# A change to a kernel

A Trainium2 kernel in Tile. Each change is traced through the code before it is run; then its result is given, and at the end why.

## The inputs

From the reference program:

~~~python
D_MODEL = 2048
BATCH = 1
SEQ = 256
DEPTH = 1
D_MIX = D_MODEL
D_LRU = D_MIX // 2
D_SC = D_MIX - D_LRU
N_LRU_HEADS = 8
LRU_HEAD_DIM = D_LRU // N_LRU_HEADS
N_SC_HEADS = 8
LRU_CONV_WIDTH = 4
SC_CONV_WIDTH = 3
LRU_C = 8.0
D_FF = 5632
FFN_RESIDUAL_SCALE = 0.5
NORM_EPS = 1e-6
D_IN_PROJ = 2 * D_LRU + 3 * D_SC
kernel_name = "hawk_shortconv_macaron_hybrid"
_drawn_inputs = setup_inputs
def setup_inputs(seed: int = 0) -> dict:
    key = jax.random.key(seed)
    ks = jax.random.split(key, 32)
    f32 = jnp.float32
    def normal(k, shape, fan_in):
        return jax.random.normal(k, shape, f32) * (fan_in ** -0.5)
    def gain(k, shape):
        return 1.0 + 0.02 * jax.random.normal(k, shape, f32)
    def small(k, shape):
        return 0.01 * jax.random.normal(k, shape, f32)
    L = DEPTH
    a0 = jax.random.uniform(ks[13], (L, D_LRU), f32, 0.9, 0.999) ** (1.0 / LRU_C)
    lru_lambda = jnp.log(a0) - jnp.log1p(-a0)
    return {
        "x": jax.random.normal(ks[0], (BATCH, SEQ, D_MODEL), f32),
        "ffn1_norm": gain(ks[1], (L, D_MODEL)),
        "ffn1_w_gate": normal(ks[2], (L, D_MODEL, D_FF), D_MODEL),
        "ffn1_w_up": normal(ks[3], (L, D_MODEL, D_FF), D_MODEL),
        "ffn1_w_down": normal(ks[4], (L, D_FF, D_MODEL), D_FF),
        "mix_norm": gain(ks[5], (L, D_MODEL)),
        "w_in": normal(ks[6], (L, D_MODEL, D_IN_PROJ), D_MODEL),
        "lru_conv_w": normal(ks[7], (L, LRU_CONV_WIDTH, D_LRU), LRU_CONV_WIDTH),
        "lru_conv_b": small(ks[8], (L, D_LRU)),
        "lru_w_a": normal(ks[9], (L, N_LRU_HEADS, LRU_HEAD_DIM, LRU_HEAD_DIM), LRU_HEAD_DIM),
        "lru_b_a": small(ks[10], (L, N_LRU_HEADS, LRU_HEAD_DIM)),
        "lru_w_i": normal(ks[11], (L, N_LRU_HEADS, LRU_HEAD_DIM, LRU_HEAD_DIM), LRU_HEAD_DIM),
        "lru_b_i": small(ks[12], (L, N_LRU_HEADS, LRU_HEAD_DIM)),
        "lru_lambda": lru_lambda,
        "sc_conv_w": normal(ks[14], (L, SC_CONV_WIDTH, D_SC), SC_CONV_WIDTH),
        "lru_out_norm": gain(ks[15], (L, D_LRU)),
        "sc_out_norm": gain(ks[16], (L, D_SC)),
        "w_out": normal(ks[17], (L, D_MIX, D_MODEL), D_MIX),
        "ffn2_norm": gain(ks[18], (L, D_MODEL)),
        "ffn2_w_gate": normal(ks[19], (L, D_MODEL, D_FF), D_MODEL),
        "ffn2_w_up": normal(ks[20], (L, D_MODEL, D_FF), D_MODEL),
        "ffn2_w_down": normal(ks[21], (L, D_FF, D_MODEL), D_FF),
        "final_norm": gain(ks[22], (D_MODEL,)),
    }
def setup_inputs(seed=0):
    import zlib
    import numpy as np
    out = dict(_drawn_inputs(seed))
    spreads = {}
    factors = {'ffn1_norm': 4.861,
     'lru_b_a': 49.762,
     'lru_b_i': 30.866,
     'lru_out_norm': 109.378,
     'sc_out_norm': 110.947,
     'ffn2_norm': 27.404,
     'final_norm': 22.639}
    for name, (base, spread) in spreads.items():
        noise = np.random.default_rng([zlib.crc32(name.encode()), seed]).standard_normal(out[name].shape)
        drawn = base * np.exp(spread * noise) if base else spread * noise
        out[name] = __import__('jax').numpy.asarray(drawn.astype(out[name].dtype))
    for name, factor in factors.items():
        out[name] = (out[name] * factor).astype(out[name].dtype)
    return out
~~~

## The kernel

This version passes the check below.

~~~python
import math
from collections import deque
from contextlib import ExitStack
import concourse.bass as bass
import concourse.tile as tile
from concourse import mybir
from concourse._compat import with_exitstack
from concourse.masks import make_identity
F32 = mybir.dt.float32
F32R = mybir.dt.float32r
AF = mybir.ActivationFunctionType
ALU = mybir.AluOpType
AX = mybir.AxisListType
P = 128
D = 2048
S = 256
FF = 5632
NT = S // P
KD = D // P
KF = FF // P
CW = 512
NC_D = D // CW
UK = 4
NH = 8
EPS = 1e-6
SQRT_FLOOR = 2.0**-114
class Engine:
    pinned = False
    def __init__(self, tc, engine):
        self.tc, self.engine = tc, engine
    def __getattr__(self, name):
        def call(*args, **kwargs):
            ins = getattr(self.engine, name)(*args, **kwargs)
            return self.tc.keep_in_program_order(ins) if Engine.pinned else ins
        return call
@with_exitstack
def hybrid_block(ctx: ExitStack, tc: tile.TileContext, a: dict, out: bass.AP):
    nc = tc.nc
    Engine.pinned = False
    dve, act, pe = (Engine(tc, e) for e in (nc.vector, nc.scalar, nc.tensor))
    x = a["x"][0]
    out = out[0]
    pending = deque()
    owed = [0.0]
    def defer(cost, fn):
        pending.append((cost, fn))
    def flush():
        while pending:
            pending.popleft()[1]()
    def pump(budget):
        owed[0] = min(owed[0], 0.0) + budget
        while pending and owed[0] > 0:
            cost, fn = pending.popleft()
            fn()
            owed[0] -= cost
    const = ctx.enter_context(tc.tile_pool(name="const", bufs=1))
    raws = ctx.enter_context(tc.tile_pool(name="raws", bufs=3))
    splits = ctx.enter_context(tc.tile_pool(name="splits", bufs=2))
    bigs = ctx.enter_context(tc.tile_pool(name="bigs", bufs=10))
    work = ctx.enter_context(tc.tile_pool(name="work", bufs=2))
    psum = ctx.enter_context(tc.tile_pool(name="psum", bufs=8, space=bass.MemoryType.PSUM))
    def bank(name):
        return psum.tile([P, 512], F32, tag="ps", name=name)
    def f32(ap):
        return ap.bitcast(F32)
    xres = const.tile([P, NT, D], F32, name="xres")
    def load_x(c):
        cs = slice(c * CW, (c + 1) * CW)
        nc.sync.dma_start(xres[:, :, cs], x[:, cs].rearrange("(t p) d -> p t d", p=P))
    ident = const.tile([P, P], F32, name="ident")
    make_identity(nc, ident)
    ones = const.tile([P, P], F32, name="ones")
    dve.memset(ones, 1.0)
    vec = {}
    def load_vectors(group, name, engine):
        n = sum(g[2] for g in group)
        rows = const.tile([n, P], F32, name=f"rows_{name}")
        cols = const.tile([P, n], F32, name=f"cols_{name}")
        at = 0
        for key, ap, k in group:
            engine.dma_start(rows[at : at + k, :], ap.rearrange("(r p) -> r p", p=P))
            vec[key] = cols[:, at : at + k]
            at += k
        def turn():
            pv = bank(f"pv_{name}")
            pe.transpose(pv[:, :n], rows, ident[:n, :n])
            dve.tensor_copy(cols, pv[:, :n])
        return turn
    first_turn = load_vectors([("ffn1_norm", a["ffn1_norm"][0], 16)], "first", nc.sync)
    load_x(0)
    first_turn()
    turns = [
        load_vectors(
            [
                ("mix_norm", a["mix_norm"][0], 16),
                ("ffn2_norm", a["ffn2_norm"][0], 16),
                ("lru_lambda", a["lru_lambda"][0], 8),
                ("lru_conv_b", a["lru_conv_b"][0], 8),
                ("lru_b_a", a["lru_b_a"][0].rearrange("h d -> (h d)"), 8),
                ("lru_b_i", a["lru_b_i"][0].rearrange("h d -> (h d)"), 8),
                ("lru_out_norm", a["lru_out_norm"][0], 8),
                ("sc_out_norm", a["sc_out_norm"][0], 8),
            ],
            "many",
            nc.gpsimd,
        ),
        load_vectors(
            [
                ("lru_conv_w", a["lru_conv_w"][0].rearrange("k d -> (k d)"), 32),
                ("sc_conv_w", a["sc_conv_w"][0].rearrange("k d -> (k d)"), 24),
            ],
            "conv",
            nc.gpsimd,
        ),
    ]
    def big(name):
        return bigs.tile([P, UK, 2 * S], F32R, tag="big", name=name)
    extra = []
    turn_of = {"raw": 0, "split": 0, "hold": False}
    def load(src, name, pieces=((0, UK),), loaded=None, kept=False):
        if kept is None and extra and not turn_of["hold"]:
            turn_of["raw"] += 1
            kept = turn_of["raw"] % 5 > 2
        if kept:
            raw = extra[0].tile([P, UK, CW], F32, tag="kept", name=f"raw_{name}", bufs=2)
        else:
            raw = raws.tile([P, UK, CW], F32, tag="raw", name=f"raw_{name}")
        for i, e in pieces:
            nc.sync.dma_start(raw[:, i:e, :], src[i * P : e * P].rearrange("(j p) c -> p j c", p=P))
            if loaded:
                loaded(i)
        return raw
    def parts_of(raw, name, pieces=((0, 2), (2, UK)), split=None):
        pool, bufs = splits, 2
        if extra:
            turn_of["split"] += 1
            if turn_of["split"] % 3 == 0:
                pool, bufs = extra[0], 1
        hi = pool.tile([P, UK, CW], F32R, tag="hi", name=f"hi_{name}", bufs=bufs)
        lo = pool.tile([P, UK, CW], F32R, tag="lo", name=f"lo_{name}", bufs=bufs)
        for i, e in pieces:
            if split:
                split(i)
            act.copy(hi[:, i:e, :], raw[:, i:e, :])
            if split:
                dve.tensor_tensor(lo[:, i:e, :], raw[:, i:e, :], f32(hi[:, i:e, :]), op=ALU.subtract)
        if not split:
            dve.tensor_tensor(lo, raw, f32(hi), op=ALU.subtract)
        return [(hi[:, j, :], lo[:, j, :]) for j in range(UK)]
    def unit(src, name):
        return parts_of(load(src, name, kept=None), name)
    def stationary(tile, t):
        return [(tile[:, j, t * P : (t + 1) * P], tile[:, j, S + t * P : S + (t + 1) * P]) for j in range(UK)]
    def multiply(targets, blk, apart=False):
        more = dict(skip_group_check=True) if apart else {}
        for ps, st, begin, _ in targets:
            for j in range(UK):
                pe.matmul(ps, st[j][0], blk[j][0], start=begin and j == 0, stop=False, **more)
                pe.matmul(ps, st[j][1], blk[j][0], start=False, stop=False, **more)
        for ps, st, _, end in targets:
            for j in range(UK):
                pe.matmul(ps, st[j][0], blk[j][1], start=False, stop=end and j == UK - 1, **more)
    class Norm:
        def __init__(self, name, gain):
            self.name, self.gain = name, gain
            self.xT = [None] * (KD // UK)
            self.ss = work.tile([P, NT, NC_D], F32, tag="ss", name=f"ss_{name}")
        def squares(self, c):
            for t in range(NT):
                junk = work.tile([P, CW], F32, tag="junk", name=f"junk_{self.name}_{c}_{t}", bufs=1)
                act.activation(
                    junk, xres[:, t, c * CW : (c + 1) * CW], AF.Square, accum_out=self.ss[:, t, c : c + 1]
                )
        def turn(self, ks):
            for k in ks:
                pt = bank(f"pt_{self.name}_{k}")[:, :S]
                for t in range(NT):
                    pe.transpose(pt[:, t * P : (t + 1) * P], xres[:, t, k * P : (k + 1) * P], ident)
                g = self.gain[:, k : k + 1]
                if k % UK == 0:
                    self.xT[k // UK] = big(f"xT_{self.name}_{k // UK}")
                xT = self.xT[k // UK][:, k % UK, :]
                hi, lo = xT[:, :S], xT[:, S:]
                act.activation(hi, pt, AF.Copy, scale=g)
                dve.scalar_tensor_tensor(lo, pt, g, f32(hi), op0=ALU.mult, op1=ALU.subtract)
        def later(self, c):
            defer(1.6, lambda: self.turn(range(4 * c, 4 * c + 4)))
            defer(0.1, lambda: self.squares(c))
        def factor(self):
            tot = work.tile([P, NT], F32, tag="tot", name=f"tot_{self.name}")
            dve.reduce_sum(tot, self.ss, axis=AX.X)
            self.r = inv_sqrt(tot, D, self.name)
        def rows(self):
            pb = bank(f"pb_{self.name}")
            for t in range(NT):
                dg = work.tile([P, P], F32, tag="diag", name=f"diag_{self.name}_{t}", bufs=1)
                dve.tensor_scalar(dg, ident, self.r[:, t : t + 1], None, op0=ALU.mult)
                pe.matmul(pb[:, t * P : (t + 1) * P], ones, dg, start=True, stop=True)
            self.bc = work.tile([P, S], F32, tag="bc", name=f"bc_{self.name}")
            dve.tensor_copy(self.bc, pb[:, :S])
    def inv_sqrt(tot, n, name, w=NT):
        def t(tag):
            return work.tile([P, w], F32, tag=f"{tag}{w}", name=f"{tag}_{name}")
        v, s, y, q, r = (t(tag) for tag in "vsyqr")
        dve.tensor_scalar(v, tot, 1.0 / n, EPS, op0=ALU.mult, op1=ALU.add)
        act.activation(s, v, AF.Sqrt)
        dve.reciprocal(y, s)
        dve.tensor_tensor(q, y, y, op=ALU.mult)
        dve.tensor_tensor(q, q, v, op=ALU.mult)
        dve.tensor_scalar(q, q, -0.5, 1.5, op0=ALU.mult, op1=ALU.add)
        dve.tensor_tensor(r, y, q, op=ALU.mult)
        return r
    def columns(w, c0, xT, name):
        ps = [bank(f"ps_{name}_{f}") for f in range(4)]
        for u in range(KD // UK):
            blk = unit(w[u * UK * P : (u + 1) * UK * P, c0 : c0 + CW], f"{name}_{u}")
            for j in range(UK):
                hi, lo = blk[j]
                x = xT[u][:, j, :]
                for f in range(4):
                    fs = slice(f * P, (f + 1) * P)
                    begin, end = u == 0 and j == 0, u == KD // UK - 1 and j == UK - 1
                    pe.matmul(ps[f], hi[:, fs], x, start=begin, stop=False)
                    pe.matmul(ps[f][:, :S], lo[:, fs], x[:, :S], start=False, stop=end)
            pump(1.5)
        return ps
    def product(w, c, us, y, name, stagger=False, between=None):
        ps = [bank(f"ps_{name}_{t}") for t in range(NT)]
        cs = slice(c * CW, (c + 1) * CW)
        late = []
        for i, u in enumerate(us):
            blk = unit(w[u * UK * P : (u + 1) * UK * P, cs], f"{name}_{u}")
            begin, end = i == 0, i == len(us) - 1
            if stagger and i >= len(us) - 2:
                late.append((u, blk, begin, end))
            else:
                multiply([(ps[t], stationary(y(u), t), begin, end) for t in range(NT)], blk)
            if between:
                between(i)
            pump(1.5)
        for t in range(NT):
            for u, blk, begin, end in late:
                multiply([(ps[t], stationary(y(u), t), begin, end)], blk)
        return ps
    def seven_of(x0, x1, v, spare, parts):
        a11, a12, a21, a22 = v[0, 0], v[0, 1], v[1, 0], v[1, 1]
        dve.tensor_tensor(spare, a21, a22, op=ALU.add)
        dve.tensor_tensor(a21, a11, a21, op=ALU.subtract)
        dve.tensor_tensor(a11, spare, a11, op=ALU.subtract)
        dve.tensor_tensor(a12, a12, a11, op=ALU.subtract)
        sf = {0: stationary(x0, 0), 1: stationary(x1, 0), 3: stationary(x1, 1)}
        for (i, q), (hi, lo) in zip(((4, spare), (5, a11), (6, a21), (2, a12)), parts):
            act.copy(hi, q)
            dve.tensor_tensor(lo, q, f32(hi), op=ALU.subtract)
            sf[i] = [(hi[:, j, :], lo[:, j, :]) for j in range(UK)]
        return sf
    def quad(tile):
        return tile.rearrange("p (j c) -> p j c", j=UK)
    def seven(w, rows, c0, sf, xs, name, keep, between=None):
        a, c, e, d = (bank(f"ps_{name}_{n}") for n in "aced")
        def get(u, n, kept=False):
            src = w[u * UK * P : (u + 1) * UK * P, c0 + n * CW : c0 + (n + 1) * CW]
            return load(src, f"{name}_{u}{n}", kept=kept)
        (r0, r1), two = rows, len(xs) > 1
        w11, w12 = get(r0, 0, True), get(r0, 1, True)
        b2, w22 = get(xs[0][0], 1), get(r1, 1)
        b3 = get(xs[1][0], 1) if two else None
        a2, w21 = get(xs[0][0], 0), get(r1, 0)
        a3 = get(xs[1][0], 0) if two else None
        def snap(ps, n):
            s = keep(f"{n}_{name}")
            act.copy(s, ps)
            return s
        def product_of(i, raw, ps, begin=False, end=True):
            multiply([(ps, sf[i], begin, end)], parts_of(raw, f"{name}_p{i}"), True)
        def usual(i, raw, n, *targets):
            blk = parts_of(raw, f"{name}_x{i}{n}")
            multiply([(ps, stationary(xs[i][1], t), b, z) for ps, t, b, z in targets], blk, True)
        product_of(0, w11, a, True)
        s1 = snap(a, "s1")
        dve.tensor_tensor(w11, w12, w11, op=ALU.subtract)
        product_of(4, w11, c, True)
        s5 = snap(c, "s5")
        usual(0, b2, 1, (e, 1, True, not two), (c, 0, False, False))
        dve.tensor_tensor(w11, w22, w11, op=ALU.subtract)
        product_of(5, w11, a)
        u2 = snap(a, "u2")
        if between:
            between()
        if two:
            usual(1, b3, 1, (e, 1, False, True), (c, 0, False, False))
        dve.tensor_tensor(w12, w22, w12, op=ALU.subtract)
        product_of(6, w12, a)
        u3 = snap(a, "u3")
        product_of(2, w22, c)
        usual(0, a2, 0, (d, 0, True, False), (a, 1, False, False))
        dve.tensor_tensor(w11, w21, w11, op=ALU.subtract)
        product_of(3, w11, a, end=not two)
        if two:
            usual(1, a3, 0, (a, 1, False, True), (d, 0, False, False))
        product_of(1, w21, d)
        dve.tensor_tensor(u3, u3, s5, op=ALU.add)
        dve.tensor_tensor(u3, e, u3, op=ALU.add)
        dve.tensor_tensor(u2, c, u2, op=ALU.add)
        dve.tensor_tensor(s1, d, s1, op=ALU.add)
        return {(1, 1): u3, (0, 1): u2, (1, 0): a, (0, 0): s1}
    def ffn(tag, norm, after, opening=None):
        with tc.tile_pool(name=f"ffn{tag}", bufs=1) as fp:
            extra.append(fp)
            turn_of["hold"] = True
            wg, wu, wd = (a[f"ffn{tag}_w_{s}"][0] for s in ("gate", "up", "down"))
            def keep(name, dt=F32):
                return fp.tile([P, CW], dt, tag="keep", name=name, bufs=13)
            hidden = {}
            turned = {}
            waiting = []
            def turn_hidden(u, t, h, again):
                if u not in hidden:
                    hidden[u] = big(f"h{tag}_{u}")
                pt = bank(f"ph{tag}_{u}_{t}")
                for j in range(UK):
                    pe.transpose(pt[:, j * P : (j + 1) * P], h[:, j * P : (j + 1) * P], ident)
                pt = pt.rearrange("p (j c) -> p j c", j=UK)
                hi = hidden[u][:, :, t * P : (t + 1) * P]
                lo = hidden[u][:, :, S + t * P : S + (t + 1) * P]
                act.copy(hi, pt)
                dve.tensor_tensor(lo, pt, f32(hi), op=ALU.subtract)
                if again:
                    act.copy(quad(h), pt)
                    turned[u, t] = quad(h)
            def settle():
                while waiting:
                    turn_hidden(*waiting.pop(0))
            if opening:
                Engine.pinned = True
                pg = opening(wg)
                Engine.pinned = False
                flush()
            else:
                pg = product(wg, 0, range(4), norm.xT.__getitem__, f"g{tag}_0")
                flush()
            norm.factor()
            norm.rows()
            sg = [keep(f"sg{tag}_0_{t}") for t in range(NT)]
            for t in range(NT):
                act.activation(sg[t], pg[t], AF.Silu, scale=norm.r[:, t : t + 1])
            vs = [fp.tile([P, UK, 2, S], F32, tag="kept", name=f"v{tag}_{i}", bufs=2) for i in range(2)]
            vs = [vs[u // 2][:, :, u % 2, :] for u in range(4)]
            bcs = norm.bc.unsqueeze(1).to_broadcast([P, UK, S])
            xs = []
            for u in range(4):
                x = f32(norm.xT[u])
                dve.tensor_tensor(vs[u], x[:, :, :S], x[:, :, S:], op=ALU.add)
                dve.tensor_tensor(vs[u], vs[u], bcs, op=ALU.mult)
                xs.append(big(f"x{tag}_{u}"))
                act.copy(xs[u][:, :, :S], vs[u])
                dve.tensor_tensor(xs[u][:, :, S:], vs[u], f32(xs[u][:, :, :S]), op=ALU.subtract)
                if u == 1:
                    pair = [big(f"xs{tag}_{i}") for i in range(2)]
                    sf = seven_of(
                        xs[0], xs[1], {(t, i): vs[i][:, :, t * P : (t + 1) * P] for t in range(NT) for i in range(2)},
                        quad(keep(f"spare{tag}")),
                        [(b[:, :, o : o + P], b[:, :, o + P : o + S]) for b in pair for o in (0, S)],
                    )
            xs = list(enumerate(xs))[2:]
            pu = product(wu, 0, range(4), norm.xT.__getitem__, f"u{tag}_0")
            for t in range(NT):
                dve.scalar_tensor_tensor(sg[t], pu[t], norm.r[:, t : t + 1], sg[t], op0=ALU.mult, op1=ALU.mult)
                waiting.append((0, t, sg[t], False))
            turn_of["hold"] = False
            if tag == 1:
                prepare()
            def down(last):
                us = sorted(set(hidden) | {w[0] for w in waiting})
                def update(c, t, ps):
                    xr = xres[:, t, c * CW : (c + 1) * CW]
                    Engine.pinned = last and tag == 2 and c == NC_D - 1
                    dve.scalar_tensor_tensor(xr, ps, 0.5, xr, op0=ALU.mult, op1=ALU.add)
                    if last:
                        after(c, t)
                for c in (0, 3):
                    end = last and tag == 2 and c == NC_D - 1
                    ps = product(
                        wd, c, us, hidden.get, f"d{tag}_{us[0]}_{c}", end, (lambda i: settle()) if c == 0 else None
                    )
                    for t in range(NT):
                        update(c, t, ps[t])
                    if c == 0:
                        m, n = us[-2:]
                        sh = seven_of(
                            hidden[m], hidden[n], {(t, i): turned[u, t] for t in range(NT) for i, u in ((0, m), (1, n))},
                            quad(keep(f"hspare{tag}_{m}")),
                            [[quad(keep(f"hs{tag}_{m}_{i}_{z}", F32R)) for z in range(2)] for i in range(4)],
                        )
                        q = seven(wd, (m, n), CW, sh, [(u, hidden[u]) for u in us[:-2]], f"d{tag}_{m}", keep)
                        for c1 in (1, 2):
                            for t in range(NT):
                                update(c1, t, q[t, c1 - 1])
                hidden.clear()
                turned.clear()
            for s in range(5):
                c0 = CW + 2 * s * CW
                g = seven(wg, (0, 1), c0, sf, xs, f"g{tag}_{s}", keep, settle)
                for q in ((1, 1), (0, 1), (1, 0), (0, 0)):
                    if q == (1, 0):
                        z = keep(f"z{tag}_{s}")
                        act.activation(z, g[q], AF.Silu)
                        g[q] = z
                    else:
                        act.activation(g[q], g[q], AF.Silu)
                h = seven(wu, (0, 1), c0, sf, xs, f"u{tag}_{s}", keep)
                for t, n in ((1, 1), (0, 1), (1, 0), (0, 0)):
                    dve.tensor_tensor(g[t, n], h[t, n], g[t, n], op=ALU.mult)
                    waiting.append((1 + 2 * s + n, t, g[t, n], s % 2 == 0))
                if s % 2 == 0:
                    down(s == 4)
            extra.clear()
    def small(name):
        return const.tile([P, NH], F32, name=name)
    sp2, hba, hbi = small("sp2"), small("hba"), small("hbi")
    def prepare():
        for t in turns:
            t()
        lam = vec["lru_lambda"]
        m, e, den, sr, s2, pl = (small(f"lam_{n}") for n in ("abs", "exp", "den", "s", "s2", "poly"))
        act.activation(m, lam, AF.Abs)
        act.activation(e, m, AF.Exp, scale=-1.0)
        dve.tensor_scalar(den, e, 2.0, None, op0=ALU.add)
        dve.reciprocal(den, den)
        dve.tensor_tensor(sr, e, den, op=ALU.mult)
        dve.tensor_tensor(s2, sr, sr, op=ALU.mult)
        dve.tensor_scalar(pl, s2, 2.0 / 17, 2.0 / 15, op0=ALU.mult, op1=ALU.add)
        for d in (13, 11, 9, 7, 5, 3, 1):
            dve.tensor_tensor(pl, pl, s2, op=ALU.mult)
            dve.tensor_scalar(pl, pl, 2.0 / d, None, op0=ALU.add)
        dve.tensor_tensor(pl, pl, sr, op=ALU.mult)
        dve.tensor_scalar(sp2, lam, -1.0, 0.0, op0=ALU.mult, op1=ALU.max)
        dve.tensor_tensor(sp2, sp2, pl, op=ALU.add)
        dve.tensor_scalar(sp2, sp2, 2.0, None, op0=ALU.mult)
        dve.tensor_scalar(hba, vec["lru_b_a"], 0.5, None, op0=ALU.mult)
        dve.tensor_scalar(hbi, vec["lru_b_i"], 0.5, None, op0=ALU.mult)
    n1 = Norm("n1", vec["ffn1_norm"])
    def opening(wg):
        ps = [bank(f"ps_g1_0_{t}") for t in range(NT)]
        for u in range(KD // UK):
            src = wg[u * UK * P : (u + 1) * UK * P, :CW]
            if u == 0:
                pieces = ((0, 1), (1, 2), (2, 4))
                raw = load(src, "g1_0_0", pieces, lambda i: load_x(1) if i == 1 else None)
                blk = parts_of(raw, "g1_0_0", pieces, lambda i: n1.turn((i,) if i < 2 else (2, 3)))
            else:
                blk = unit(src, f"g1_0_{u}")
            for j in range(UK):
                begin, end = u == 0 and j == 0, u == KD // UK - 1 and j == UK - 1
                for t in range(NT):
                    yh, yl = stationary(n1.xT[u], t)[j]
                    pe.matmul(ps[t], yh, blk[j][0], start=begin, stop=False)
                    pe.matmul(ps[t], yl, blk[j][0], start=False, stop=False)
                    pe.matmul(ps[t], yh, blk[j][1], start=False, stop=end)
                if j == (u > 0) and u + 1 < NC_D:
                    if u:
                        load_x(u + 1)
                        n1.squares(u - 1)
                    n1.turn(range(4 * u + 4, 4 * u + 8))
                elif j == 2 and u + 1 == NC_D:
                    n1.squares(u - 1)
                    n1.squares(u)
        return ps
    held = {}
    def to_mixer(c, t):
        if t == 0:
            if c == 0:
                held["nm"] = Norm("nm", vec["mix_norm"])
        else:
            held["nm"].later(c)
    ffn(1, n1, to_mixer, opening)
    nm = held["nm"]
    with tc.tile_pool(name="mixer", bufs=1) as mp, tc.tile_pool(name="mixw", bufs=2) as mw:
        wgate = {}
        def gate_weights(key, src):
            raw = raws.tile([P, NH, P], F32, tag="raw", name=f"rawgate_{key}")
            nc.sync.dma_start(raw, src.rearrange("h i j -> i h j"))
            both = bigs.tile([P, 2, NH, P], F32R, tag="big", name=f"gate_{key}")
            hi, lo = both[:, 0], both[:, 1]
            act.copy(hi, raw)
            dve.tensor_tensor(lo, raw, f32(hi), op=ALU.subtract)
            wgate[key] = (hi, lo)
        yT = []
        acc = mp.tile([P, 2, S], F32, name="acc")
        bc2 = mp.tile([P, S], F32, name="bc2")
        w_in = a["w_in"][0]
        cw, scw = vec["lru_conv_w"], vec["sc_conv_w"]
        zx, gv, hs, vs, ds, ts, cc, ys, xcs = ({} for _ in range(9))
        def tmp(tag, name, w=S, dt=F32, bufs=2):
            return mw.tile([P, w], dt, tag=tag, name=f"{tag}_{name}", bufs=bufs)
        def halves(ps, name):
            b = tmp("half", name, bufs=4)
            act.copy(b, ps[:, S:])
            return b
        def conv_lru(q):
            z = zx.pop(q)
            xc = tmp("xc", q, bufs=3)
            act.activation(
                xc, z[:, :S], AF.Identity, scale=cw[:, q : q + 1], bias=vec["lru_conv_b"][:, q : q + 1]
            )
            for kk in range(1, 4):
                w1 = cw[:, 8 * kk + q : 8 * kk + q + 1]
                dve.scalar_tensor_tensor(xc, z[:, kk : kk + S], w1, xc, op0=ALU.mult, op1=ALU.add)
            xcs[q] = xc
        def gates(q):
            xc = xcs.pop(q)
            xs = tmp("xs", q, 2 * S, F32R)
            act.copy(xs[:, :S], xc)
            dve.tensor_tensor(xs[:, S:], xc, f32(xs[:, :S]), op=ALU.subtract)
            th = {}
            for g, hb in (("a", hba), ("i", hbi)):
                hi, lo = wgate[g]
                pg = bank(f"pgate_{g}_{q}")
                pe.matmul(pg[:, :S], hi[:, q, :], xs[:, :S], start=True, stop=False)
                pe.matmul(pg[:, :S], hi[:, q, :], xs[:, S:], start=False, stop=False)
                pe.matmul(pg[:, :S], lo[:, q, :], xs[:, :S], start=False, stop=True)
                th[g] = tmp(f"th{g}", q, bufs=1)
                act.activation(th[g], pg[:, :S], AF.Tanh, bias=hb[:, q : q + 1], scale=0.5)
            T = hs[q]
            sp = sp2[:, q : q + 1]
            act.activation(T, th["a"], AF.Tanh, bias=sp, scale=sp)
            v = vs[q // 4][:, (q % 4) * S : (q % 4 + 1) * S]
            dve.scalar_tensor_tensor(v, th["i"], 1.0, xc, op0=ALU.add, op1=ALU.mult)
        def roots(half):
            T = ts[half]
            d = tmp("d", half, 4 * S, bufs=1)
            dve.tensor_scalar(d, T, 1.0, None, op0=ALU.add)
            dve.tensor_scalar(T, T, SQRT_FLOOR, None, op0=ALU.max)
            act.activation(T, T, AF.Sqrt)
            ds[half] = d
        def inverse(q):
            d = ds[q // 4][:, (q % 4) * S : (q % 4 + 1) * S]
            dve.reciprocal(d, d)
        def drive(half):
            T, v, d = ts[half], vs[half], ds[half]
            dve.tensor_tensor(v, v, d, op=ALU.mult)
            dve.tensor_tensor(v, v, T, op=ALU.mult)
            dve.tensor_scalar(d, d, 2.0, -1.0, op0=ALU.mult, op1=ALU.add)
        def scan(q):
            o = slice((q % 4) * S, (q % 4 + 1) * S)
            d, v = ds[q // 4][:, o], vs[q // 4][:, o]
            dve.tensor_tensor_scan(hs[q], d, v, 0.0, op0=ALU.mult, op1=ALU.add)
        def finish(y, k, gain, grp, first):
            sq = tmp("ysq", k)
            act.activation(sq, y, AF.Square)
            ac = acc[:, grp, :]
            if first:
                dve.tensor_copy(ac, sq)
            else:
                dve.tensor_tensor(ac, ac, sq, op=ALU.add)
            hi, lo = yT[k // UK][:, k % UK, :S], yT[k // UK][:, k % UK, S:]
            act.activation(hi, y, AF.Copy, scale=gain)
            dve.scalar_tensor_tensor(lo, y, gain, f32(hi), op0=ALU.mult, op1=ALU.subtract)
        def gelu(q):
            g = gv.pop(q)
            g2 = tmp("g2", q)
            act.activation(g2, g, AF.Square)
            act.activation(g2, g2, AF.Copy, scale=0.044715, bias=1.0)
            dve.tensor_tensor(g2, g2, g, op=ALU.mult)
            act.activation(g2, g2, AF.Tanh, scale=math.sqrt(2.0 / math.pi))
            dve.scalar_tensor_tensor(g2, g2, 1.0, g, op0=ALU.add, op1=ALU.mult)
            dve.scalar_tensor_tensor(g2, g2, 0.5, hs.pop(q), op0=ALU.mult, op1=ALU.mult)
            finish(g2, q, vec["lru_out_norm"][:, q : q + 1], 0, q == 0)
        def conv_short(q):
            z = cc.pop(q)
            dve.tensor_tensor(z[:, 2:], z[:, 2:], bc2, op=ALU.mult)
            y = tmp("y", q, bufs=8)
            act.activation(y, z[:, :S], AF.Copy, scale=scw[:, q : q + 1])
            for kk in range(1, 3):
                w1 = scw[:, 8 * kk + q : 8 * kk + q + 1]
                dve.scalar_tensor_tensor(y, z[:, kk : kk + S], w1, y, op0=ALU.mult, op1=ALU.add)
            dve.tensor_tensor(y, y, bc, op=ALU.mult)
            ys[q] = y
        def lru_x(ps, half):
            qs = range(4 * half, 4 * half + 4)
            for f, q in enumerate(qs):
                z = tmp("zx", q, S + 3, bufs=4)
                nc.gpsimd.memset(z[:, :3], 0.0)
                b = halves(ps[f], f"x{q}")
                dve.tensor_tensor(b, ps[f][:, :S], b, op=ALU.add)
                dve.tensor_tensor(z[:, 3:], b, bc, op=ALU.mult)
                zx[q] = z
            ts[half] = tmp("T", half, 4 * S)
            vs[half] = tmp("v", half, 4 * S, bufs=1)
            for q in qs:
                hs[q] = ts[half][:, (q % 4) * S : (q % 4 + 1) * S]
                defer(1.2, lambda q=q: conv_lru(q))
                defer(0.8, lambda q=q: gates(q))
            defer(1.2, lambda: roots(half))
            for q in qs:
                defer(1.7, lambda q=q: inverse(q))
            defer(2.8, lambda: drive(half))
            for q in qs:
                defer(0.6, lambda q=q: scan(q))
        def lru_gate(ps, half):
            for f in range(4):
                q = 4 * half + f
                g = tmp("g", q, bufs=4)
                b = halves(ps[f], f"g{q}")
                dve.tensor_tensor(g, ps[f][:, :S], b, op=ALU.add)
                dve.tensor_tensor(g, g, bc, op=ALU.mult)
                gv[q] = g
                defer(1.9, lambda q=q: gelu(q))
        def sc_c(ps, half):
            for f in range(4):
                q = 4 * half + f
                c = tmp("cc", q, S + 2, bufs=5)
                nc.gpsimd.memset(c[:, :2], 0.0)
                act.copy(c[:, 2:], ps[f][:, S:])
                dve.tensor_tensor(c[:, 2:], ps[f][:, :S], c[:, 2:], op=ALU.add)
                cc[q] = c
        def sc_x(ps, half):
            for f in range(4):
                q = 4 * half + f
                c = cc[q][:, 2:]
                b = halves(ps[f], f"sx{q}")
                dve.tensor_tensor(b, ps[f][:, :S], b, op=ALU.add)
                dve.tensor_tensor(c, b, c, op=ALU.mult)
                defer(1.5, lambda q=q: conv_short(q))
        def sc_b(ps, half):
            if any(4 * half + f not in ys for f in range(4)):
                flush()
            for f in range(4):
                q = 4 * half + f
                y = ys.pop(q)
                b = halves(ps[f], f"b{q}")
                dve.tensor_tensor(b, ps[f][:, :S], b, op=ALU.add)
                dve.tensor_tensor(y, b, y, op=ALU.mult)
                defer(0.8, lambda q=q, y=y: finish(y, NH + q, vec["sc_out_norm"][:, q : q + 1], 1, q == 0))
        order = [
            (lru_x, 0, 0), (lru_x, 0, 1), (sc_c, 3, 0), (lru_gate, 1, 0), (sc_x, 4, 0),
            (lru_gate, 1, 1), (sc_c, 3, 1), (sc_x, 4, 1), (sc_b, 2, 0), (sc_b, 2, 1),
        ]
        for i, (use, part, half) in enumerate(order):
            ps = columns(w_in, part * (D // 2) + half * CW, nm.xT, f"in_{part}_{half}")
            if i == 0:
                flush()
                nm.factor()
                nm.rows()
                bc = nm.bc
                dve.tensor_tensor(bc2, bc, bc, op=ALU.mult)
                gate_weights("a", a["lru_w_a"][0])
                gate_weights("i", a["lru_w_i"][0])
                yT += [big(f"yT_{u}") for u in range(KD // UK)]
            use(ps, half)
        n2 = Norm("n2", vec["ffn2_norm"])
        w_out = a["w_out"][0]
        rs = []
        for c in range(NC_D):
            cs = slice(c * CW, (c + 1) * CW)
            for g in range(2):
                if c == 0 and g == 1:
                    flush()
                ps = product(w_out, c, (2 * g, 2 * g + 1), yT.__getitem__, f"o{c}_{g}")
                if c == 0:
                    pst = bank(f"pst_{g}")
                    for t in range(NT):
                        pe.matmul(
                            pst[:, t : t + 1], acc[:, g, t * P : (t + 1) * P], ones[:, :1], start=True, stop=True
                        )
                    tot = work.tile([P, NT], F32, tag="tot", name=f"tot_y{g}")
                    dve.tensor_copy(tot, pst[:, :NT])
                    rs.append(inv_sqrt(tot, D // 2, f"y{g}"))
                for t in range(NT):
                    xr = xres[:, t, cs]
                    dve.scalar_tensor_tensor(xr, ps[t], rs[g][:, t : t + 1], xr, op0=ALU.mult, op1=ALU.add)
            n2.later(c)
    fss = const.tile([P, NT, NC_D], F32, name="fss")
    ov = out.rearrange("(t p) d -> p t d", p=P)
    def last(c, t):
        if c == 0 and t == 0:
            held["fin"] = bigs.tile([P, D], F32, tag="big", name="fin")
            nc.scalar.dma_start(held["fin"], a["final_norm"].partition_broadcast(P))
        fin = held["fin"]
        cs = slice(c * CW, (c + 1) * CW)
        xr = xres[:, t, cs]
        part = fss[:, t, c : c + 1]
        junk = work.tile([P, CW], F32, tag="junk", name=f"junk_f_{c}_{t}", bufs=1)
        act.activation(junk, xr, AF.Square, accum_out=part)
        def single(tag):
            return work.tile([P, 1], F32, tag=tag, name=f"{tag}_{t}")
        if c < NC_D - 1:
            dve.scalar_tensor_tensor(xr, xr, -0.5, fin[:, cs], op0=ALU.mult, op1=ALU.mult)
            if c == NC_D - 2:
                pre = held[t] = single("pre")
                dve.reduce_sum(pre, fss[:, t, : c + 1], axis=AX.X)
                dve.tensor_scalar(pre, pre, 1.0 / D, EPS, op0=ALU.mult, op1=ALU.add)
                if t == 0:
                    lastgain = fin[:, D - CW :]
                    dve.tensor_scalar(lastgain, lastgain, -0.5, None, op0=ALU.mult)
                act.activation(single("root"), pre, AF.Sqrt)
            return
        v, y, q, r = (single(f"f{n}") for n in "vyqr")
        act.activation(y, part, AF.Sqrt, bias=held[t], scale=1.0 / D)
        dve.reciprocal(y, y)
        dve.scalar_tensor_tensor(v, part, 1.0 / D, held[t], op0=ALU.mult, op1=ALU.add)
        dve.scalar_tensor_tensor(q, v, y, y, op0=ALU.mult, op1=ALU.mult)
        dve.scalar_tensor_tensor(r, q, -3.0, y, op0=ALU.add, op1=ALU.mult)
        for engine, begin, end in ((act, 0, 256), (dve, 1536, 2048), (act, 256, 768), (dve, 768, 1536)):
            o = slice(begin, end)
            xo = xres[:, t, o]
            if begin == D - CW:
                dve.scalar_tensor_tensor(xo, xo, r, fin[:, o], op0=ALU.mult, op1=ALU.mult)
            elif engine is act:
                act.activation(xo, xo, AF.Copy, scale=r)
            else:
                dve.tensor_scalar(xo, xo, r, None, op0=ALU.mult)
            nc.sync.dma_start(ov[:, t, o], xo)
    ffn(2, n2, last)
_INS = [
    "x", "ffn1_norm", "ffn1_w_gate", "ffn1_w_up", "ffn1_w_down", "mix_norm", "w_in",
    "lru_conv_w", "lru_conv_b", "lru_w_a", "lru_b_a", "lru_w_i", "lru_b_i", "lru_lambda",
    "sc_conv_w", "lru_out_norm", "sc_out_norm", "w_out",
    "ffn2_norm", "ffn2_w_gate", "ffn2_w_up", "ffn2_w_down", "final_norm",
]
def kernel(**inputs):
    import numpy as _np
    import concourse.bacc as _bacc
    import concourse.tile as _tile
    from concourse import mybir as _mybir
    from concourse.bass_utils import run_bass_kernel_spmd as _run
    nc = _bacc.Bacc("TRN2", target_bir_lowering=False, num_devices=1, dynamic_dma_scratch_size=2048)
    arrays, args = {}, {}
    for name in _INS:
        v = _np.ascontiguousarray(inputs[name])
        arrays[f"in_{name}_dram"] = v
        args[name] = nc.dram_tensor(
            f"in_{name}_dram", v.shape, _mybir.dt.from_np(v.dtype), kind="ExternalInput"
        ).ap()
    o = nc.dram_tensor("out_0_dram", (1, S, D), F32, kind="ExternalOutput").ap()
    with _tile.TileContext(nc) as tc:
        hybrid_block(tc, args, o)
    r = _run(nc, [arrays], core_ids=[0])
    return r.results[0]["out_0_dram"]
~~~

## The check

Each version is built for the chip and then run in the instruction-level simulator with its race detector on. The run must end, and the outputs must be finite and agree with the reference within bounds. A version can fail by a data race, a semaphore race, a deadlock, NaN or inf, wrong values, a read of memory that it has not written, or a refusal by the build. The simulator fills memory that was never written with NaN and refuses most reads of bytes that still belong to an earlier tile. Tile gives a tile its slot at its first write; tiles of one tag take their slots in the order in which the code first writes them, while other ready work may be reordered; a deadlock over slots is found when the kernel is built. The race detector takes semaphore waits and drains, with what follows from them, as order. Queue order serves between TensorE's matmuls and transposes, except in the row-tile case below; on another engine it does not order a compute instruction's write after an earlier compute instruction's read, whatever the distance. It also counts as data races, when nothing orders them, two engines on one PSUM bank and 32-partition quadrant, reads included; two matmuls from different row tiles of one tiling mode into one bank and quadrant; and two Pool instructions in which different Q7 cores both read or both write the same 16 partitions, the cores being counted from each operand's start partition. A wait on an engine's compute instruction covers its earlier compute instructions. Most reads of SBUF or PSUM bytes last written under another tensor's name are refused, padding included.

## Change 1, to the kernel above

~~~diff
--- before.py
+++ after.py
@@ -256,10 +256,10 @@
         return sf
     def quad(tile):
         return tile.rearrange("p (j c) -> p j c", j=UK)
-    def seven(w, rows, c0, sf, xs, name, keep, between=None):
+    def seven(w, rows, cols, sf, xs, name, keep, done, between=None):
         a, c, e, d = (bank(f"ps_{name}_{n}") for n in "aced")
         def get(u, n, kept=False):
-            src = w[u * UK * P : (u + 1) * UK * P, c0 + n * CW : c0 + (n + 1) * CW]
+            src = w[u * UK * P : (u + 1) * UK * P, cols[n] : cols[n] + CW]
             return load(src, f"{name}_{u}{n}", kept=kept)
         (r0, r1), two = rows, len(xs) > 1
         w11, w12 = get(r0, 0, True), get(r0, 1, True)
@@ -282,29 +282,28 @@
         product_of(4, w11, c, True)
         s5 = snap(c, "s5")
         usual(0, b2, 1, (e, 1, True, not two), (c, 0, False, False))
+        if between:
+            between()
         dve.tensor_tensor(w11, w22, w11, op=ALU.subtract)
         product_of(5, w11, a)
         u2 = snap(a, "u2")
-        if between:
-            between()
         if two:
             usual(1, b3, 1, (e, 1, False, True), (c, 0, False, False))
         dve.tensor_tensor(w12, w22, w12, op=ALU.subtract)
         product_of(6, w12, a)
         u3 = snap(a, "u3")
+        done(1, 1, e, [u3, s5])
         product_of(2, w22, c)
+        done(0, 1, c, [u2])
         usual(0, a2, 0, (d, 0, True, False), (a, 1, False, False))
         dve.tensor_tensor(w11, w21, w11, op=ALU.subtract)
         product_of(3, w11, a, end=not two)
         if two:
             usual(1, a3, 0, (a, 1, False, True), (d, 0, False, False))
+        done(1, 0, a, [])
         product_of(1, w21, d)
-        dve.tensor_tensor(u3, u3, s5, op=ALU.add)
-        dve.tensor_tensor(u3, e, u3, op=ALU.add)
-        dve.tensor_tensor(u2, c, u2, op=ALU.add)
-        dve.tensor_tensor(s1, d, s1, op=ALU.add)
-        return {(1, 1): u3, (0, 1): u2, (1, 0): a, (0, 0): s1}
-    def ffn(tag, norm, after, opening=None):
+        done(0, 0, d, [s1])
+    def ffn(tag, norm, after, opening=False):
         with tc.tile_pool(name=f"ffn{tag}", bufs=1) as fp:
             extra.append(fp)
             turn_of["hold"] = True
@@ -331,24 +330,11 @@
             def settle():
                 while waiting:
                     turn_hidden(*waiting.pop(0))
-            if opening:
-                Engine.pinned = True
-                pg = opening(wg)
-                Engine.pinned = False
-                flush()
-            else:
-                pg = product(wg, 0, range(4), norm.xT.__getitem__, f"g{tag}_0")
-                flush()
-            norm.factor()
-            norm.rows()
-            sg = [keep(f"sg{tag}_0_{t}") for t in range(NT)]
-            for t in range(NT):
-                act.activation(sg[t], pg[t], AF.Silu, scale=norm.r[:, t : t + 1])
             vs = [fp.tile([P, UK, 2, S], F32, tag="kept", name=f"v{tag}_{i}", bufs=2) for i in range(2)]
             vs = [vs[u // 2][:, :, u % 2, :] for u in range(4)]
-            bcs = norm.bc.unsqueeze(1).to_broadcast([P, UK, S])
-            xs = []
-            for u in range(4):
+            xs, sf = [], {}
+            def normalise(u):
+                bcs = norm.bc.unsqueeze(1).to_broadcast([P, UK, S])
                 x = f32(norm.xT[u])
                 dve.tensor_tensor(vs[u], x[:, :, :S], x[:, :, S:], op=ALU.add)
                 dve.tensor_tensor(vs[u], vs[u], bcs, op=ALU.mult)
@@ -357,61 +343,119 @@
                 dve.tensor_tensor(xs[u][:, :, S:], vs[u], f32(xs[u][:, :, :S]), op=ALU.subtract)
                 if u == 1:
                     pair = [big(f"xs{tag}_{i}") for i in range(2)]
-                    sf = seven_of(
-                        xs[0], xs[1], {(t, i): vs[i][:, :, t * P : (t + 1) * P] for t in range(NT) for i in range(2)},
-                        quad(keep(f"spare{tag}")),
-                        [(b[:, :, o : o + P], b[:, :, o + P : o + S]) for b in pair for o in (0, S)],
+                    sf.update(
+                        seven_of(
+                            xs[0], xs[1],
+                            {(t, i): vs[i][:, :, t * P : (t + 1) * P] for t in range(NT) for i in range(2)},
+                            quad(keep(f"spare{tag}")),
+                            [(b[:, :, o : o + P], b[:, :, o + P : o + S]) for b in pair for o in (0, S)],
+                        )
                     )
+            ps = {(m, t): bank(f"ps_{m}{tag}_0_{t}") for m in "gu" for t in range(NT)}
+            Engine.pinned = opening
+            for u in range(KD // UK):
+                for m, w in (("g", wg), ("u", wu)):
+                    n = f"{m}{tag}_0_{u}"
+                    src = w[u * UK * P : (u + 1) * UK * P, :CW]
+                    if opening and (u, m) == (0, "g"):
+                        pieces = ((0, 1), (1, 2), (2, 4))
+                        raw = load(src, n, pieces, lambda i: load_x(1) if i == 1 else None)
+                        blk = parts_of(raw, n, pieces, lambda i: norm.turn((i,) if i < 2 else (2, 3)))
+                        for j in range(UK):
+                            for t in range(NT):
+                                yh, yl = stationary(norm.xT[u], t)[j]
+                                pe.matmul(ps[m, t], yh, blk[j][0], start=j == 0, stop=False)
+                                pe.matmul(ps[m, t], yl, blk[j][0], start=False, stop=False)
+                                pe.matmul(ps[m, t], yh, blk[j][1], start=False, stop=False)
+                        continue
+                    raw = load(src, n)
+                    if opening and u < 2 and m == "u":
+                        load_x(u + 2)
+                    blk = parts_of(raw, n, ((0, 2), (2, 4)), (lambda i: None) if opening else None)
+                    if opening and u < 3 and m == "u":
+                        norm.turn(range(4 * u + 4, 4 * u + 8))
+                        if u == 0:
+                            norm.squares(0)
+                        norm.squares(u + 1)
+                    multiply([(ps[m, t], stationary(norm.xT[u], t), u == 0, u == 3) for t in range(NT)], blk)
+                    pump(1.5)
+                    if (u, m) == (1, "u"):
+                        Engine.pinned = False
+                        flush()
+                    elif (u, m) == (2, "u") and opening or (u, m) == (2, "g") and not opening:
+                        norm.factor()
+                    elif (u, m) == (3, "g") and opening or (u, m) == (2, "u"):
+                        norm.rows()
+                        normalise(0)
+                    if u == 3:
+                        for k in range(len(xs), len(xs) + 2):
+                            if k < 4:
+                                normalise(k)
+            for k in range(len(xs), 4):
+                normalise(k)
             xs = list(enumerate(xs))[2:]
-            pu = product(wu, 0, range(4), norm.xT.__getitem__, f"u{tag}_0")
             for t in range(NT):
-                dve.scalar_tensor_tensor(sg[t], pu[t], norm.r[:, t : t + 1], sg[t], op0=ALU.mult, op1=ALU.mult)
-                waiting.append((0, t, sg[t], False))
+                sg = keep(f"sg{tag}_0_{t}")
+                act.activation(sg, ps["g", t], AF.Silu, scale=norm.r[:, t : t + 1])
+                dve.scalar_tensor_tensor(sg, ps["u", t], norm.r[:, t : t + 1], sg, op0=ALU.mult, op1=ALU.mult)
+                waiting.append((0, t, sg, False))
             turn_of["hold"] = False
             if tag == 1:
                 prepare()
             def down(last):
                 us = sorted(set(hidden) | {w[0] for w in waiting})
-                def update(c, t, ps):
+                m, n = us[-2:]
+                def update(c, t, *parts):
                     xr = xres[:, t, c * CW : (c + 1) * CW]
-                    Engine.pinned = last and tag == 2 and c == NC_D - 1
-                    dve.scalar_tensor_tensor(xr, ps, 0.5, xr, op0=ALU.mult, op1=ALU.add)
+                    for p in parts:
+                        dve.scalar_tensor_tensor(xr, p, 0.5, xr, op0=ALU.mult, op1=ALU.add)
                     if last:
                         after(c, t)
                 for c in (0, 3):
                     end = last and tag == 2 and c == NC_D - 1
                     ps = product(
-                        wd, c, us, hidden.get, f"d{tag}_{us[0]}_{c}", end, (lambda i: settle()) if c == 0 else None
+                        wd, c, us[:-2] + [n, m], hidden.get, f"d{tag}_{m}_{c}", end,
+                        (lambda i: settle()) if c == 0 else None,
                     )
+                    Engine.pinned = end
                     for t in range(NT):
                         update(c, t, ps[t])
                     if c == 0:
-                        m, n = us[-2:]
                         sh = seven_of(
                             hidden[m], hidden[n], {(t, i): turned[u, t] for t in range(NT) for i, u in ((0, m), (1, n))},
                             quad(keep(f"hspare{tag}_{m}")),
                             [[quad(keep(f"hs{tag}_{m}_{i}_{z}", F32R)) for z in range(2)] for i in range(4)],
                         )
-                        q = seven(wd, (m, n), CW, sh, [(u, hidden[u]) for u in us[:-2]], f"d{tag}_{m}", keep)
-                        for c1 in (1, 2):
-                            for t in range(NT):
-                                update(c1, t, q[t, c1 - 1])
+                        got = {}
+                        def add(t, b, ps, tiles):
+                            got[t, b] = [ps] + tiles
+                            if (0, b) in got and (1, b) in got:
+                                for i in range(NT):
+                                    update(2 - b, i, *got[i, b])
+                        seven(wd, (m, n), (2 * CW, CW), sh, [(u, hidden[u]) for u in us[:-2]], f"d{tag}_{m}", keep, add)
                 hidden.clear()
                 turned.clear()
             for s in range(5):
-                c0 = CW + 2 * s * CW
-                g = seven(wg, (0, 1), c0, sf, xs, f"g{tag}_{s}", keep, settle)
-                for q in ((1, 1), (0, 1), (1, 0), (0, 0)):
-                    if q == (1, 0):
-                        z = keep(f"z{tag}_{s}")
-                        act.activation(z, g[q], AF.Silu)
-                        g[q] = z
-                    else:
-                        act.activation(g[q], g[q], AF.Silu)
-                h = seven(wu, (0, 1), c0, sf, xs, f"u{tag}_{s}", keep)
-                for t, n in ((1, 1), (0, 1), (1, 0), (0, 0)):
-                    dve.tensor_tensor(g[t, n], h[t, n], g[t, n], op=ALU.mult)
-                    waiting.append((1 + 2 * s + n, t, g[t, n], s % 2 == 0))
+                cs = (CW + 2 * s * CW, 2 * CW + 2 * s * CW)
+                sg = {}
+                def total(ps, tiles):
+                    for p in tiles[1:]:
+                        dve.tensor_tensor(tiles[0], tiles[0], p, op=ALU.add)
+                    if not tiles:
+                        return ps
+                    dve.tensor_tensor(tiles[0], ps, tiles[0], op=ALU.add)
+                    return tiles[0]
+                def gate(t, n, ps, tiles):
+                    g = total(ps, tiles)
+                    sg[t, n] = tiles[0] if tiles else keep(f"z{tag}_{s}")
+                    act.activation(sg[t, n], g, AF.Silu)
+                def up(t, n, ps, tiles):
+                    dve.tensor_tensor(sg[t, n], total(ps, tiles), sg[t, n], op=ALU.mult)
+                    if (t, n) == (1, 0):
+                        settle()
+                    waiting.append((1 + 2 * s + n, t, sg[t, n], s % 2 == 0))
+                seven(wg, (0, 1), cs, sf, xs, f"g{tag}_{s}", keep, gate, settle)
+                seven(wu, (0, 1), cs, sf, xs, f"u{tag}_{s}", keep, up)
                 if s % 2 == 0:
                     down(s == 4)
             extra.clear()
@@ -440,32 +484,6 @@
         dve.tensor_scalar(hba, vec["lru_b_a"], 0.5, None, op0=ALU.mult)
         dve.tensor_scalar(hbi, vec["lru_b_i"], 0.5, None, op0=ALU.mult)
     n1 = Norm("n1", vec["ffn1_norm"])
-    def opening(wg):
-        ps = [bank(f"ps_g1_0_{t}") for t in range(NT)]
-        for u in range(KD // UK):
-            src = wg[u * UK * P : (u + 1) * UK * P, :CW]
-            if u == 0:
-                pieces = ((0, 1), (1, 2), (2, 4))
-                raw = load(src, "g1_0_0", pieces, lambda i: load_x(1) if i == 1 else None)
-                blk = parts_of(raw, "g1_0_0", pieces, lambda i: n1.turn((i,) if i < 2 else (2, 3)))
-            else:
-                blk = unit(src, f"g1_0_{u}")
-            for j in range(UK):
-                begin, end = u == 0 and j == 0, u == KD // UK - 1 and j == UK - 1
-                for t in range(NT):
-                    yh, yl = stationary(n1.xT[u], t)[j]
-                    pe.matmul(ps[t], yh, blk[j][0], start=begin, stop=False)
-                    pe.matmul(ps[t], yl, blk[j][0], start=False, stop=False)
-                    pe.matmul(ps[t], yh, blk[j][1], start=False, stop=end)
-                if j == (u > 0) and u + 1 < NC_D:
-                    if u:
-                        load_x(u + 1)
-                        n1.squares(u - 1)
-                    n1.turn(range(4 * u + 4, 4 * u + 8))
-                elif j == 2 and u + 1 == NC_D:
-                    n1.squares(u - 1)
-                    n1.squares(u)
-        return ps
     held = {}
     def to_mixer(c, t):
         if t == 0:
@@ -473,7 +491,7 @@
                 held["nm"] = Norm("nm", vec["mix_norm"])
         else:
             held["nm"].later(c)
-    ffn(1, n1, to_mixer, opening)
+    ffn(1, n1, to_mixer, True)
     nm = held["nm"]
     with tc.tile_pool(name="mixer", bufs=1) as mp, tc.tile_pool(name="mixw", bufs=2) as mw:
         wgate = {}
~~~

### Trace

**Step 1. The hunks.**
- `seven`: takes `cols` instead of `c0`, a `done` callback, and `between` moved ahead of `product_of(5, …)`. It touches banks a, c, e, d, keep tiles s1, s5, u2, u3, and raw slices.
- `ffn` head: `opening` becomes a flag; the two separate products become one loop over u and m with four banks `ps[m, t]`. `normalise(u)` holds the former `vs`/`xs` work (tags "kept", "big", "keep").
- `down`: unit order `us[:-2] + [n, m]`, `update` with several parts, `add` collecting quadrants, columns `(2*CW, CW)`.
- The five-trip loop: `gate` and `up` callbacks, and an extra `settle()` in `up`.
- `opening(wg)` removed; the call passes `True`.

**Step 2. Does each `done` see a finished sum?** `done(1, 1, e, [u3, s5])` follows the last write of e: `usual(1, b3, 1, (e, 1, False, True), …)`, or `(e, 1, True, not two)` when there is only one extra unit. c receives product 4, two usual terms and `product_of(2, w22, c)`, then `done(0, 1, c, [u2])`. a gets product 3 and the usual terms before `done(1, 0, a, [])`; d ends with `product_of(1, w21, d)`. The removed tail gave u3+s5+e, c+u2, a, d+s1. `total` adds `tiles[1:]` into `tiles[0]`, then the bank, giving the same four sums. s1, s5, u2 and u3 are written by `snap` under those names before each callback.

**Step 3. Opening loop: is every operand there first?**
- (0,g): `load_x(0)` came before; the split callback runs `norm.turn` for k = 0, 1, then 2–3, filling `xT[0]`. Each bank opens with `start=j == 0` on its first matmul only.
- (0,u): `load_x(2)` is issued; `norm.turn(range(4, 8))` reads column block 1, loaded by the callback at piece start 1. Squares 0 and 1 run. `multiply` starts the u banks with `u == 0`.
- (1,u): `load_x(3)`, turn 8–11 over block 2, squares 2, then pinning ends.
- (2,u): turn 12–15, squares 3, then `factor()`.
- (3,g): `rows()`, `normalise(0)`, then the `u == 3` loop `range(1, 3)`; (3,u): `range(3, 5)` with `k < 4`, so 3 only.

All four columns of `ss` are written before `reduce_sum`, and `bc` before `normalise(0)`. The last unit closes groups through `u == 3` as `end`.

**Step 4. Second ffn: can `norm.xT[3]` still be None?** Each `w_out` column block pumps four times 1.5, while `later(c)` costs 1.7, so only `later(3)` is pending. The pump after (0,g) runs its turn, and the `flush()` after (1,u) covers its squares. `factor()` follows at (2,g), `rows()` at (2,u). Every read of `xT[3]` comes at u = 3, so None cannot occur.

**Step 5. PSUM slots, eight.** The loop holds 4 banks; `turn` uses one at a time in code and `rows` one. A `seven` holds 4, plus a `ph` bank during `settle`. At the moved `between`, a, c, e are written and d is not. In `up` at (1, 0), e and c already have their final reads issued. Two engines sharing a bank do so only through one tile, whose accesses Tile orders. The Trainium skill's PSUM page requires that protection per bank and quadrant; concurrent products go to other banks. No new tile waits on a reader written later.

**Step 6. Tag "big", ten slots.** xT 4, x0, x1, pair 2, x2, x3 make 10. Hidden tiles come after the last reader of xT, so 6 plus at most 4 hidden. At s=1, h4 is first written in `up` after the previous `down`; h3, h6, h5 follow. h0–h2 have no later readers. The bound is met exactly, without excess.

**Step 7. Tag "keep", thirteen slots.** In the loop, four gate results plus s1, s5, u2, u3 of `up` make 8, with at most a few waiting tiles. In `down`: four `turned`, `hspare` and eight `hs` make 13. The following `seven` adds four after `seven_of` has last read `hspare` and the `turned` tiles: 12. Holding e, u3 and s5 until `done(0, 1, …)` raises nothing above that. "kept": v0 and v1 fill two slots; the loop's `load(src, n)` uses raws, and `hold` stays set until all `normalise` calls are over. w11 and w12 then wait only on earlier readers.

**Step 8. Unit order in `down`: is `hidden[u]` present?** At s=0, `gate`'s settle turns u=0. `up` appends (2, t=1) and (2, t=0), and its `settle()` at (1, 0) turns both before appending u=1. So `us` = [0, 1, 2], the order is 0, 2, 1, and `between(0)` settles u=1 after the first unit. Middle, s=2: u=4 was turned in s=1, u=3 in this gate, u=6 in `up`; order 3, 4, 6, 5 with 5 settled after 3. Last: 7, 8, 10, 9, likewise. `turned` holds both m and n for even s before `seven_of`. With the last two staggered, two split blocks are live, within two slots plus the extra one.

**Step 9. Columns and updates.** `cols[1] = CW` and `update(2 - b, …)` maps b=1 to block 1 and b=0 to block 2, agreeing. Each part is added as 0.5·p. The b=1 pair completes first, so `last` sees blocks 0, 1, 2, 3, and `fss[:, t, :3]` is complete for `pre`. `Engine.pinned = end` is set after each product, and remains set through the final updates.

**Step 10. `gate`/`up` aliasing.** `sg[t, n]` is u3, u2, z or s1 of the gate `seven`, distinct tiles. For (1, 0), z is first written by ScalarE from bank a. `up` multiplies into `sg`; one input may be PSUM (bank a), the other SBUF, within the PSUM page's limit of one PSUM tensor input to VectorE. `turn_hidden` overwrites `h` only after the transposes that feed `pt`, a real data dependency.

**Step 11. Removed code and closures.** No explicit waits go with `opening`; Tile derives them. `xs` is rebound only after the last `normalise`; `sg = {}` follows the tuples already put into `waiting`.

**Step 12. Weighing.** No fault emerged. The riskiest access is `hidden.get(n)` being used before `m` in the reordered `down`; `if (t, n) == (1, 0): settle()` closes it by turning both halves of n first. Slot use at exactly 10 and 13 leaves some residual risk. The forecast is a pass.

Verdict before the run: it passes the check (chance of passing: 85 in 100).

### Result

The version passed the check. It also gave the right result on a Trainium2 chip.

## Why change 1 passed

A near version read memory that it had not written, or went out of bounds:

~~~text
RuntimeError: Attempt to read data for sbuf tensor fss_8011 (id: 974) accessed memory that's partially uninitialized
~~~

From that version to this one:

~~~diff
--- before.py
+++ after.py
@@ -257,8 +257,8 @@
     def quad(tile):
         return tile.rearrange("p (j c) -> p j c", j=UK)
-    def seven(w, rows, c0, sf, xs, name, keep, done, between=None):
+    def seven(w, rows, cols, sf, xs, name, keep, done, between=None):
         a, c, e, d = (bank(f"ps_{name}_{n}") for n in "aced")
         def get(u, n, kept=False):
-            src = w[u * UK * P : (u + 1) * UK * P, c0 + n * CW : c0 + (n + 1) * CW]
+            src = w[u * UK * P : (u + 1) * UK * P, cols[n] : cols[n] + CW]
             return load(src, f"{name}_{u}{n}", kept=kept)
         (r0, r1), two = rows, len(xs) > 1
@@ -432,10 +432,10 @@
                             if (0, b) in got and (1, b) in got:
                                 for i in range(NT):
-                                    update(1 + b, i, *got[i, b])
-                        seven(wd, (m, n), CW, sh, [(u, hidden[u]) for u in us[:-2]], f"d{tag}_{m}", keep, add)
+                                    update(2 - b, i, *got[i, b])
+                        seven(wd, (m, n), (2 * CW, CW), sh, [(u, hidden[u]) for u in us[:-2]], f"d{tag}_{m}", keep, add)
                 hidden.clear()
                 turned.clear()
             for s in range(5):
-                c0 = CW + 2 * s * CW
+                cs = (CW + 2 * s * CW, 2 * CW + 2 * s * CW)
                 sg = {}
                 def total(ps, tiles):
@@ -455,6 +455,6 @@
                         settle()
                     waiting.append((1 + 2 * s + n, t, sg[t, n], s % 2 == 0))
-                seven(wg, (0, 1), c0, sf, xs, f"g{tag}_{s}", keep, gate, settle)
-                seven(wu, (0, 1), c0, sf, xs, f"u{tag}_{s}", keep, up)
+                seven(wg, (0, 1), cs, sf, xs, f"g{tag}_{s}", keep, gate, settle)
+                seven(wu, (0, 1), cs, sf, xs, f"u{tag}_{s}", keep, up)
                 if s % 2 == 0:
                     down(s == 4)
~~~

The place most easily broken is `last(c, t)`. At `c == NC_D - 2`, that is c = 2, it runs `dve.reduce_sum(pre, fss[:, t, : c + 1], axis=AX.X)`, which reads columns 0, 1 and 2 of `fss`. Each column is written only by that block's own call, through `accum_out=part`.

The rewritten `seven` reports the n = 1 quadrants first: `done(1, 1, …)`, `done(0, 1, …)`, then `done(1, 0, …)`, `done(0, 0, …)`. `add` therefore completes the b = 1 pair first. Here `(2 * CW, CW)` loads block 1 for n = 1, and `update(2 - b, …)` sends b = 1 to block 1. Blocks arrive as 0, 1, 2, 3, so columns 0 to 2 exist when `pre` is formed.

The near version passed `CW` as `c0`, which put block 2 at n = 1, and called `update(1 + b, …)`. Its values would have matched their columns, but block 2 finished before block 1. At t = 0, `fss` columns 0 and 2 were written and column 1 was not. The message names `fss` as partially uninitialized; it does not print the instruction, so `reduce_sum` is the likely reader.

The rule comes from the code and the message: every column a reduction reads must be written earlier.

The trace in hindsight. Step 9 decided it: "The b=1 pair completes first, so `last` sees blocks 0, 1, 2, 3". Step 12 then ranked `hidden.get(n)` as riskiest, though the neighbouring failure lay in `fss`.

Step 2, "two usual terms" for c: that holds only when `two`; `down` at s = 0 passes `us[:-2]` = [0], so one.

Step 4, "the `flush()` after (1,u) covers its squares": the pump after (0,g) leaves 1.5 − 1.6 = −0.1, and the pump after (0,u) makes 1.4, which runs the squares. `flush()` then finds nothing pending.

The pass settles the doubt over 10 "big" and 13 "keep" slots for the build.

To carry over. When a change reorders the completion of blocks that feed per-block callbacks, list the new call order and check that any callback reading a prefix of columns runs after every column in it has been written.
